# A change to a kernel

A Trainium2 kernel in raw Bass. Each change is traced through the code before it is run; then its result is given, and at the end why.

## The inputs

From the reference program:

~~~python
D_MODEL = 1024
BATCH = 1
SEQ = 512
DEPTH = 2
N_META = 16
RMS_EPS = 1e-6
GN_EPS = 64e-5
RWKV_HEADS = 12
RWKV_HEAD_DIM = 64
RWKV_DIM = RWKV_HEADS * RWKV_HEAD_DIM
DECAY_LORA = 64
AAA_LORA = 64
GATE_LORA = 128
RWKV_COLS = 3 * RWKV_DIM + DECAY_LORA + AAA_LORA + GATE_LORA
S5_DIM = D_MODEL - RWKV_DIM
S5_GROUP = 16
S5_GROUPS = S5_DIM // S5_GROUP
S5_STATE = 64
EVEN_IN = RWKV_COLS + S5_DIM
FOX_HEADS = 16
FOX_HEAD_DIM = D_MODEL // FOX_HEADS
ODD_IN = 3 * D_MODEL + FOX_HEADS
Q_BLOCK = 128
D_FF = 2816
CONV_WIDTH = 3
N_EVEN = (DEPTH + 1) // 2
N_ODD = DEPTH // 2
kernel_name = 'hybrid_rwkv7_s5_fox_convffn'
~~~

The reference program's inputs, by name, type and shape:

~~~text
x: float32 [1, 512, 1024]
meta_tokens: float32 [16, 1024]
mix_norm: float32 [2, 1024]
ffn_norm: float32 [2, 1024]
even_w_in: float32 [1, 1024, 2816]
even_w_out: float32 [1, 1024, 1024]
rwkv_mu: float32 [1, 2560]
rwkv_w0: float32 [1, 768]
rwkv_w2: float32 [1, 64, 768]
rwkv_a0: float32 [1, 768]
rwkv_a2: float32 [1, 64, 768]
rwkv_g2: float32 [1, 128, 768]
rwkv_k_k: float32 [1, 768]
rwkv_k_a: float32 [1, 768]
rwkv_r_k: float32 [1, 12, 64]
rwkv_ln_w: float32 [1, 768]
rwkv_ln_b: float32 [1, 768]
s5_a_re: float32 [1, 16, 64]
s5_a_im: float32 [1, 16, 64]
s5_log_dt: float32 [1, 16]
s5_b_re: float32 [1, 16, 64, 16]
s5_b_im: float32 [1, 16, 64, 16]
s5_c_re: float32 [1, 16, 16, 64]
s5_c_im: float32 [1, 16, 16, 64]
s5_d: float32 [1, 256]
s5_glu_w: float32 [1, 256, 256]
s5_glu_b: float32 [1, 256]
odd_w_in: float32 [1, 1024, 3088]
odd_w_out: float32 [1, 1024, 1024]
fox_b_f: float32 [1, 16]
fox_q_gain: float32 [1, 64]
fox_k_gain: float32 [1, 64]
ffn_w_up: float32 [2, 1024, 5632]
ffn_conv_w: float32 [2, 3, 5632]
ffn_conv_b: float32 [2, 5632]
ffn_w_down: float32 [2, 2816, 1024]
~~~

## The kernel

This version passes the check below. Parts that the changes do not touch are left out, as marked.

~~~python
from contextlib import ExitStack
import math
import concourse.bass as bass
from concourse import mybir
F32 = mybir.dt.float32
F32R = mybir.dt.float32r
ALU = mybir.AluOpType
ACT = mybir.ActivationFunctionType
AXX = mybir.AxisListType.X
ds = bass.ds
P = 128
D_MODEL = 1024
# ... lines 13 to 16 left out
HT = T // 2
# ... lines 18 to 20 left out
PAIRS = RWKV_DIM // P
# ... lines 22 to 24 left out
C = 64
CHUNKS = -(-T // C)
TP = CHUNKS * C
SHORT_LEVELS = max(1, (T - (CHUNKS - 1) * C - 1).bit_length() - 1)
LEVELS = 5
S5_L = 4
S5_NB = T // S5_L
G3 = 3
HEADS = (slice(0, 64), slice(64, 128))
CROSS = (HEADS, HEADS[::-1])
FOX_PAIRS = 8
TILES = [(0, N_META)] + [(t, t + P) for t in range(N_META, T, P)]
# ... lines 37 to 43 left out
MASKED = 2.0 ** 100
# ... lines 45 to 65 left out
def decoder_trunk(nc, a, out, stages=("mix0", "ffn0", "fox", "ffn1")):
    at = plan(stages)
    ctx = ExitStack()
    with ctx:
# ... lines 70 to 92 left out
        PRM = keep("PRM", N_PRM)
        IDENT = keep("IDENT", P)
# ... lines 95 to 137 left out
        ALL = z("ALL", 38, TP)
        RKV, KK, AA, SIG = ALL[:, 0:20, :], ALL[:, 20:26, :], ALL[:, 26:32, :], ALL[:, 32:38, :]
# ... lines 140 to 163 left out
        AT = z("AT", 2, PAIRS, C)
        XB = z("XB", 2, 2, 2, G3, C)
        NG = z("NG", PAIRS, C)
# ... lines 167 to 181 left out
        MQA = z("MQA", 2, PAIRS, 2, 2, C)
        BKV = z("BKV", 2, PAIRS, 3, C)
        TM = z("TM", PAIRS, C)
        SA = z("SA", PAIRS, C)
        SS0 = z("SS0", PAIRS, C)
# ... lines 187 to 220 left out
        MT = z("MT", 2)
# ... lines 222 to 237 left out
        BK = ctx.enter_context(nc.psum_tensor("BK", [P, 8, 512], F32))
        cum_dram = nc.dram_tensor("cum_dram", [16, T], F32, kind="Internal").ap()
        sems = {}
        def S(name):
            if name not in sems:
                sems[name] = ctx.enter_context(nc.semaphore(name))
            return sems[name]
# ... lines 245 to 255 left out
        def rounds(eng, n, body, first=False, last=True):
            lo, hi = (1 if first else 0), (n - 1 if last else n)
# ... lines 258 to 297 left out
        after = dict(zip(order, order[1:] + [None]))
# ... lines 299 to 305 left out
        def _(sp):
# ... lines 307 to 358 left out
            if "mix0" in stages:
# ... lines 360 to 369 left out
                for g in range(2):
                    sp.wait_ge(S(f"rec_cp{g}"), 3 * CHUNKS)
                    sp.wait_ge(S(f"state{g}"), CHUNKS - 1)
# ... lines 373 to 409 left out
        def _(po):
# ... lines 411 to 431 left out
            if "mix0" in stages:
# ... lines 433 to 502 left out
                po.memset(SS0[:, :, :], 0.0).then_inc(S("chunk_init"), 1)
# ... lines 504 to 565 left out
        def _(pe):
            def mm(o, l, r, start=True, stop=True, check=False):
                return pe.matmul(o, l, r, start=start, stop=stop, skip_group_check=check)
            def own_wait():
                pe.sem_inc(S("own_wait"), 1)
            def norm_sum(g):
                pe.wait_ge(S("sq_added"), (KD - 1) * (norm_of[g] + 1))
                for h, t in enumerate(pieces(g)):
                    x = mm(BK[:, 4 + h, 0:t.stop - t.start], ONES[:, :], SQS[g][:, 2, t])
                x.then_inc(S("sq_sum"), 1)
            def products_of(g, s, k, k0, slot, start, stop):
                xh, xl = x_in[g]
                for n, (w, x) in enumerate(((WHI, xh), (WHI, xl), (WLO, xh))):
                    for h, t in enumerate(pieces(g)):
                        last = mm(BK[:, 2 * slot + h, 0:t.stop - t.start], w[:, s, k, :], x[:, k0 + k, t],
# ... lines 581 to 608 left out
            def gemm(g):
                u0, q0, units, _ = at[g]
                if g.startswith("down"):
# ... lines 612 to 618 left out
                    rounds(pe, KD // 2, body, last=False, first=True)
                elif g.startswith("up"):
# ... lines 621 to 626 left out
                else:
# ... lines 628 to 631 left out
                    rounds(pe, units // 2, body, last=False, first=True)
            def idle_products(n):
                for _ in range(n):
                    mm(BK[:, 7, 0:P], IDENT[:, :], IDENT[:, :])
            pe.wait_ge(S("consts"), 2)
            for j in range(5):
                n = N_META if j == 0 else P
                pe.wait_ge(S(f"x_in{j}"), 16)
                for b in range(2):
                    if j:
                        pe.wait_ge(S(f"x_out{b}"), j)
                    for k in range(4):
                        x = pe.transpose(BK[:, 2 + b, P * k:P * k + n], XIN[0:n, j, P * (4 * b + k):P * (4 * b + k) + P],
                                         IDENT[0:n, 0:n])
                    x.then_inc(S(f"x_t{b}"), 1)
                if j == 3:
                    pe.wait_ge(S("prm_in"), 16 * N_PRM_ROWS)
                    pe.transpose(BK[:, 0, 0:114], PRAW[0:114, 0, :], IDENT[0:114, 0:114]).then_inc(S("prm_t"), 1)
# ... lines 650 to 652 left out
            for t in range(4):
                pe.transpose(BK[:, 1, P * t:P * t + 88], PRAW[0:88, 1 + t, :], IDENT[0:88, 0:88])
            pe.transpose(BK[:, 6, 0:8], PRAW[0:8, 5, :], IDENT[0:8, 0:8]).then_inc(S("prm_t"), 1)
            idle_products(8)
            pe.wait_ge(S("prm_cp"), 2)
            if "mix0" in stages:
# ... lines 659 to 665 left out
                def lora(j):
                    m, i = divmod(j, 2)
# ... lines 668 to 674 left out
                    for h in range(2):
                        x = mm(BK[:, 4 + h, 0:HT], W2A2[:, i, P * m:P * m + P], LOR[:, h * HT:h * HT + HT])
                    x.then_inc(S("lora_mm"), 1)
                def kk_sum(m):
# ... lines 679 to 681 left out
                    for h in range(2):
                        x = mm(BK[:, 6 + h, 0:HT], BONES[:, :], UIN[:, m % 2, h * HT:h * HT + HT])
                    x.then_inc(S("kk_sum"), 1)
                def inputs_turned():
# ... lines 686 to 688 left out
                    for n in range(2 * S5_L):
                        i, d = divmod(n, S5_L)
                        for t in range(2):
                            src = (BBM0 if d == 0 else BBM1[:, d - 1])[:, i, P * t:P * t + P]
                            c = 2 * P * (n % 2) + P * t
                            x = pe.transpose(BK[:, 4 + n // 2, c:c + P], src, IDENT[:, :])
                        x.then_inc(S("wb_t"), 1)
                for n in range(4, units):
                    i, s = divmod(n, 2)
# ... lines 698 to 706 left out
                for t in range(S5_TILES):
                    pe.wait_ge(S("ps_free"), 21 + t)
                    for i in range(2):
                        for tau in range(S5_L):
                            for q in range(4):
                                h = slice(32 * q, 32 * q + 32)
                                x = mm(BK[:, 4 - 4 * t + q, S5_NB * i:S5_NB * i + S5_NB],
# ... lines 714 to 716 left out
                pe.wait_ge(S("s5_ucp"), 2)
                for m in range(PAIRS):
                    pe.wait_ge(S("rk"), m + 1)
                    if some(m - 1):
                        pe.wait_ge(S("bonus"), m - 1)
                    for h in range(2):
                        x = mm(BK[:, 4 + 2 * (m % 2) + h, 0:HT], BONES[:, :], SIG[:, m, h * HT:h * HT + HT])
                    x.then_inc(S("bonus_mm"), 1)
                pe.wait_ge(S("s5_ucp"), 4)
                pe.wait_ge(S("c_in"), 64)
                for i in range(2):
# ... lines 728 to 764 stand in the diff
                        p = G3 * g + q
                        cols = slice(C * (G3 + q), C * (G3 + q) + C)
                        if not last:
                            for h, o in CROSS:
                                mm(BK[h, 2 + 2 * g, cols], XB[o, c % 2, g, 1, q, :], TM[o, p, :])
# ... lines 770 to 823 stand in the diff
                            for i in range(2):
                                x = mm(BK[32 * q:32 * q + 32, t, 0:P], BBM0[:, i, cols],
                                       CPW[:, 0:S5_L, i, cols], i == 0, i == 1)
                    x.then_inc(S("s5_kt"), 1)
                pe.wait_ge(S("masks"), 1)
                pe.wait_ge(S("cleared"), 7)
                pe.wait_ge(S("tilde"), 1)
                pe.wait_ge(S("bonus"), PAIRS)
                for p in range(PAIRS):
                    products(0, p)
# ... lines 834 to 866 stand in the diff
                def mean(m):
                    if some(m - 1):
                        pe.wait_ge(S("gn_d"), m - 1)
                    for h in range(2):
                        x = mm(BK[:, 4 + 2 * (m % 2) + h, 0:HT], BONES64[:, :], KK[:, m, h * HT:h * HT + HT])
                    x.then_inc(S("gn_mean"), 1)
                def variance(m):
                    pe.wait_ge(S("gn_sq"), m + 1)
                    if some(m - 1):
                        pe.wait_ge(S("gn_ln"), m - 1)
                    for h in range(2):
                        x = mm(BK[:, 2 * (m % 2) + h, 0:HT], BONES64[:, :], AA[:, m, h * HT:h * HT + HT])
                    x.then_inc(S("gn_var"), 1)
                def gate(m):
                    if m == 0:
                        pe.wait_ge(S("gn_d"), PAIRS)
                    elif m == 1:
# ... lines 884 to 886 left out
                    for h in range(2):
                        x = mm(BK[:, 6 - 4 * (m % 2) + h, 0:HT], G2[:, P * m:P * m + P], RKV[:, 19, h * HT:h * HT + HT])
                    x.then_inc(S("gate_mm"), 1)
                def states_out(t):
                    for tau in range(S5_L):
                        o = lambda r: BK[r, 4 - 4 * t + tau // 2, S5_NB * (tau % 2):S5_NB * (tau % 2) + S5_NB]
                        for sigma in range(tau + 1):
                            mm(o(slice(0, P)), KT[t][:, tau - sigma, :], UIN4[:, t, sigma, :], sigma == 0, False, check=True)
                        for i in range(2):
                            for q in range(4):
                                h = slice(32 * q, 32 * q + 32)
                                x = mm(o(h), CPW[:, tau + 1, i, P * t + 32 * q:P * t + 32 * q + 32],
# ... lines 899 to 916 left out
                for t in range(2):
                    if t:
                        pe.wait_ge(S("glu_sg"), 1)
                    for h in range(2):
                        for k in range(2):
                            x = mm(BK[:, 4 + h, 0:HT], GLW[:, k, P * t:P * t + P], UIN[:, k, h * HT:h * HT + HT],
# ... lines 923 to 932 left out
            if "fox" in stages:
                q0 = at["in1"][1]
                def qk_sum(u, b):
# ... lines 936 to 939 left out
                    for h in range(2):
                        c = slice(h * HT, h * HT + HT)
                        mm(BK[:, b + h, 0:HT], BONES64R[:, :], FSH[:, s, c], True, False)
                        x = mm(BK[:, b + h, 0:HT], BONES64R[:, :], FSL[:, s, c], False, True)
# ... lines 944 to 951 left out
                for h in range(2):
                    n = 0
                    for k in range(KD):
                        for w, x_part in ((WFH, YNH), (WFH, YNL), (WFL, YNH)):
                            x = mm(BK[0:16, 4 + h, 0:HT], w[:, k, :], x_part[:, k, h * HT:h * HT + HT],
# ... lines 957 to 959 left out
                def values(i):
# ... lines 961 to 966 left out
                    for k, (lo, n) in enumerate(TILES):
                        o = BK[:, b, P * (k - 1):P * k] if k else BK[0:N_META, b + 1, 0:P]
                        x = pe.transpose(o, QKV[:, 16 + i, lo:n], IDENT[:, :])
# ... lines 970 to 986 left out
                def scores(t):
                    i, j = divmod(t, NQ)
# ... lines 989 to 993 left out
                    lo, n = TILES[j]
                    w = n - lo
                    m = min(n, 512)
                    for e, h in enumerate(HEADS):
                        mm(BK[0:w, b + e, 0:m], QKV[h, i, lo:n], QKV[h, 8 + i, 0:m], True, False)
                    if n > m:
                        for e, h in enumerate(HEADS):
                            mm(BK[0:w, 6 + e, 496:496 + n - m], QKV[h, i, lo:n], QKV[h, 8 + i, m:n], True, False)
                    one, mask = (IDR, CMR) if j else (IDENT, CM)
                    for e in range(2):
                        x = mm(BK[0:w, b + e, lo:m], one[:, 0:w], mask[:, 0:m - lo], False, True)
                    if n > m:
                        for e in range(2):
                            x = mm(BK[0:w, 6 + e, 496:496 + n - m], one[:, 0:w], mask[:, m - lo:w], False, True)
                    x.then_inc(S("fx_s"), 1)
                def turn(t):
                    i, j = divmod(t, NQ)
# ... lines 1011 to 1014 left out
                    lo, n = TILES[j]
                    w = n - lo
                    for e in range(2):
                        pe.wait_ge(S("fx_d"), 2 * t + e + 1)
                        for k in range(j + 1):
# ... lines 1020 to 1022 left out
                            elif j < NQ - 1:
# ... lines 1024 to 1028 left out
                def mix(i, b):
# ... lines 1030 to 1036 left out
                    for k in blocks:
                        lo = max(TILES[k][0], HT * b)
# ... lines 1039 to 1072 left out
        def _(act):
# ... lines 1074 to 1076 left out
            def fn(o, i, f, **kw):
                return nc.scalar.activation(o, i, f, **kw)
            def split(g, i, s):
# ... lines 1080 to 1084 left out
                fn(WHI[:, s, 0:k, :], RAW[:, s, 0:k, :], ACT.Copy).then_inc(S("w_hi"), 1)
# ... lines 1086 to 1102 left out
            def inverse_norms(g):
# ... lines 1104 to 1106 left out
                fn(rst, banks(g, 4), ACT.Ln, scale=1.0 / D_MODEL, bias=EPS[:, 0:1]).then_inc(S("rms"), 1)
                act.wait_ge(S("rms"), 2 * n + 1)
                fn(rst, rst, ACT.Exp, scale=-0.5).then_inc(S("rms"), 1)
# ... lines 1110 to 1132 left out
            def down(g):
                h0 = h_ready[g] - KD
                def body(ii):
                    for r in range(2):
# ... lines 1137 to 1140 left out
                        elif after[g]:
# ... lines 1142 to 1145 left out
                rounds(act, KD // 2, body, first=True)
            def up(l):
# ... lines 1148 to 1153 left out
                def conv(i, s):
# ... lines 1155 to 1160 left out
                    fn(CA[:, s, t], CP[:, s, t.start + 2:T + 2], ACT.Identity, scale=PRM[:, ds(col + 4 * KF, 1)],
# ... lines 1162 to 1165 left out
                def high_part(i):
                    act.wait_ge(S("mlp_mul"), mc + i + 1)
                    fn(GH[:, ds(i, 1), t], GT[:, t].unsqueeze(1), ACT.Copy).then_inc(S("mlp_hi"), 1)
# ... lines 1169 to 1179 left out
                rounds(act, KF, body, first=True)
                conv(KF - 1, 1)
                high_part(KF - 1)
            for j in range(5):
# ... lines 1184 to 1187 left out
                fn(H[:, 4:8, t0:t0 + n], BK[:, 3, :].rearrange("p (k t) -> p k t", k=4)[:, :, 0:n], ACT.Copy)\
# ... lines 1189 to 1193 left out
            if "mix0" in stages:
# ... lines 1195 to 1204 left out
                def key_square(m):
# ... lines 1206 to 1208 left out
                    scale = PRM[:, PC_KK + m:PC_KK + m + 1]
                    fn(KK[:, m, 0:T], RKV[:, PAIRS + m, 0:T], ACT.Copy, scale=scale).then_inc(S("kk_raw"), 1)
                    fn(UIN[:, m % 2, :], RKV[:, PAIRS + m, 0:T], ACT.Square, scale=scale).then_inc(S("kk_sq"), 1)
                def shifted(n):
# ... lines 1213 to 1217 left out
                    fn(LOR[:, :] if u == 18 else RKV[:, u, 0:T], PB[:, 0, 1:T + 1], ACT.Copy, scale=OMU[:, u:u + 1])\
                        .then_inc(S("diff"), 1)
                def key_factor(m):
                    if m == 0:
                        act.wait_ge(S("kk_sum"), PAIRS)
                    elif m > 1:
                        act.wait_ge(S("k_new"), m - 1)
                    act.wait_ge(S("lora_cp"), 2 * m + 2)
                    fn(UIN[:, m % 2, :], AA[:, m, 0:T], ACT.Identity, scale=PRM[:, PC_KA + m:PC_KA + m + 1],
                       bias=OM[:, m:m + 1]).then_inc(S("k_mod"), 1)
                def rate(j):
                    m, i = divmod(j, 2)
# ... lines 1230 to 1233 left out
                def decays(m):
                    csv = CS[:, m, :].rearrange("p (c t) -> p c t", t=C)
                    fn(PP[:, m, :, 1:C + 1], csv, ACT.Exp, scale=-DECAY).then_inc(S("dec"), 1)
                    act.wait_ge(S("dec"), 2 * m + 1)
                    fn(CS[:, m, :], CS[:, m, :], ACT.Exp, scale=DECAY).then_inc(S("dec"), 1)
# ... lines 1239 to 1242 left out
                for n in range(3, 22):
# ... lines 1244 to 1263 left out
                    if n == 11:
                        act.wait_ge(S("kk_max"), PAIRS)
                        pp = SIG[:, :, 0:T]
                        fn(pp, pp, ACT.Ln, scale=LN_SHIFT).then_inc(S("kk_rn"), 1)
                        key_factor(0)
                    if n == 12:
                        act.wait_ge(S("kk_rn"), 1)
                        fn(pp, pp, ACT.Exp, scale=-0.5, bias=EPS[:, 2:3]).then_inc(S("kk_rn"), 1)
                    for m in {12: (1,), 13: (2, 3), 14: (4, 5)}.get(n, ()):
# ... lines 1273 to 1281 left out
                for b in range(S5_L):
                    act.wait_ge(S("wb_t"), 2 * b + 2)
                    fn(WBC[:, 4 * b:4 * b + 4, :].rearrange("p a b -> p (a b)"), BK[:, 4 + b, :], ACT.Copy)\
                        .then_inc(S("wb_cp"), 1)
                act.wait_ge(S("w_used"), 22)
                for t in range(S5_TILES):
                    act.wait_ge(S("s5_bum"), t + 1)
                    for i in range(2):
                        fn(U[:, i, 4 * t:4 * t + 4, 1:], BK[:, 4 - 4 * t:8 - 4 * t, S5_NB * i:S5_NB * i + S5_NB], ACT.Copy)\
                            .then_inc(S("s5_ucp"), 1)
                act.wait_ge(S("shift"), 20)
                fn(RKV[:, 19, 0:T], RKV[:, 19, 0:T], ACT.Sigmoid)
# ... lines 1294 to 1307 stand in the diff
                        fn(XB[:, c % 2, g, 1, :, :], cols(3 + 2 * g, G3), ACT.Copy, scale=-1.0).then_inc(S(f"x_up{g}"), 1)
# ... lines 1309 to 1318 stand in the diff
                        fn(SA[:, G3 * g:G3 * g + G3, :], cols(6 + g, G3), ACT.Copy).then_inc(S(f"rec_cp{g}"), 1)
                def stepped(c, g):
                    act.wait_ge(S(f"rec_mm{g}"), 3 * c + 3)
                    fn(KK[:, G3 * g:G3 * g + G3, C * c:C * c + C], cols(6 + g, G3), ACT.Copy).then_inc(S(f"rec_cp{g}"), 1)
                act.wait_ge(S("tilde"), 1)
                act.wait_ge(S("chunk_init"), 1)
                for p in range(PAIRS):
                    taken(0, p)
                for g in range(2):
                    first(0, g)
# ... lines 1329 to 1349 stand in the diff
                for g in range(2):
                    stepped(CHUNKS - 1, g)
                def squared(m):
                    act.wait_ge(S("gn_d"), m + 1)
                    fn(AA[:, m, 0:T], KK[:, m, 0:T], ACT.Square).then_inc(S("gn_sq"), 1)
                def log_variance(m):
                    act.wait_ge(S("gn_var"), m + 1)
                    fn(halves(RS6[:, m, :]), bk(2 * (m % 2), 2), ACT.Ln, bias=EPS[:, 1:2]).then_inc(S("gn_ln"), 1)
                for m in range(2):
                    squared(m)
                for m in range(PAIRS):
                    if m + 2 < PAIRS:
# ... lines 1362 to 1364 left out
                for m in range(PAIRS):
                    fn(RS6[:, m, :], RS6[:, m, :], ACT.Exp, scale=-0.5).then_inc(S("gn_rs"), 1)
                def mixed(k):
                    act.wait_ge(S("mx"), k + 1)
                    fn(ZNH[:, k, :], PT2[:, k % 2, :], ACT.Copy).then_inc(S("mx_hi"), 1)
# ... lines 1370 to 1389 left out
            if "fox" in stages:
                split("in1", 0, 1)
                inverse_norms("in1")
                def inverse_rms(i):
# ... lines 1394 to 1399 left out
                    fn(FRS[:, ds(2 * i, 2), :], FRS[:, ds(2 * i, 2), :], ACT.Exp, scale=-0.5).then_inc(S("fx_rs"), 1)
                def squares(u, s):
# ... lines 1402 to 1407 left out
                    fn(FSH[:, s, :], FSQ[:, s, :], ACT.Copy).then_inc(S("fx_sh"), 1)
# ... lines 1409 to 1415 left out
                fn(WFH[:, :, :], WF[:, :, :], ACT.Copy).then_inc(S("wf_hi"), 1)
                fn(BONES64R[:, :], BONES64[:, :], ACT.Copy)
# ... lines 1418 to 1422 left out
                fn(CUM[0:16, 1, :], CUM[0:16, 1, :], ACT.Exp, scale=-1.0).then_inc(S("f_act"), 1)
# ... lines 1424 to 1429 left out
                def values(i):
                    act.wait_ge(S("fx_vt"), i + 1)
                    b = 4 + 2 * (i % 2)
                    fn(VS[:, i, 1:NQ, :], BK[:, b, :].rearrange("p (k t) -> p k t", t=P), ACT.Copy)
                    fn(VS[0:N_META, i, 0, :], BK[0:N_META, b + 1, 0:P], ACT.Copy).then_inc(S("fx_vs"), 1)
                act.wait_ge(S("fx_const"), 1)
                fn(CMR[:, :], CM[:, :], ACT.Copy).then_inc(S("fx_const"), 1)
                fn(IDR[:, :], IDENT[:, :], ACT.Copy).then_inc(S("fx_const"), 1)
# ... lines 1438 to 1454 left out
                def exps(t):
                    i, j = divmod(t, NQ)
                    lo, n = TILES[j]
                    w = n - lo
                    if t >= BUFS:
                        act.wait_ge(S("fx_t"), t - BUFS + 1)
                    for e in range(2):
                        act.wait_ge(S("fx_mx"), 2 * t + e + 1)
                        fn(PR[0:w, t % BUFS, e, 0:n], SS[0:w, t % BUFS, e, 0:n], ACT.Exp, scale=-1.0,
                           bias=MX[0:w, j, e:e + 1], accum_out=SM[0:w, j, e:e + 1]).then_inc(S("fx_e"), 1)
                def out_pt(t):
                    i, j = divmod(t, NQ)
                    act.wait_ge(S("fx_t"), t + 1)
                    lo, n = TILES[j]
                    w = n - lo
                    if j == 0 and i:
                        act.wait_ge(S("fx_o"), i)
                    if j:
                        fn(PTT[:, :, 1:j + 1, lo:n], BK[:, 4:6, 0:P * j].rearrange("p e (k t) -> p e k t", t=P), ACT.Copy)
                    meta = BK[0:N_META, 4:6, 512 - P:512 - P + w] if j < NQ - 1 else BK[0:N_META, 6:8, HT:HT + P]
                    fn(PTT[0:N_META, :, 0, lo:n], meta, ACT.Copy).then_inc(S("fx_pt"), 1)
                def out(i):
                    act.wait_ge(S("fx_o"), i + 1)
                    fn(halves(YNH[:, i, :]), bk(6, 2), ACT.Copy).then_inc(S("ot_hi"), 1)
                exps(0)
                for t in range(FOX_TILES):
                    i, j = divmod(t, NQ)
# ... lines 1482 to 1493 left out
            for i in range(1, 8, 2):
                act.wait_ge(S("o_t"), i + 1)
                act.wait_ge(S("o_cp"), i)
                fn(OUTB[:, i // 2, 512:1024], BK[:, 5, :], ACT.Copy).then_inc(S("o_cp"), 1)
        @block.vector
        def _(ve):
# ... lines 1500 to 1583 left out
            def up(l):
# ... lines 1585 to 1593 left out
                def taken(i, s):
                    if some(uc + 2 * i + s - 1):
                        ve.wait_ge(S("conv"), uc + 2 * i + s - 1)
                    scaled(g, CP[:, s:s + 1, 2:T + 2], 2 * i + s, s)
# ... lines 1598 to 1656 left out
            if "mix0" in stages:
# ... lines 1658 to 1735 left out
                def s5_powers(lo, hi):
                    for n in range(lo, hi):
# ... lines 1738 to 1766 left out
                def new_key(m):
                    ve.wait_ge(S("k_mod"), m + 1)
                    k = RKV[:, PAIRS + m, 0:T]
                    tt(k, k, UIN[:, m % 2, :], ALU.mult).then_inc(S("k_new"), 1)
                def added_keys(m):
                    od.done(tt(AA[:, m, 0:T], AA[:, m, 0:T], KK[:, m, 0:T], ALU.mult))
                def keys_normed():
                    ve.wait_ge(S("kk_rn"), 2)
                    tt(KK[:, :, 0:T], KK[:, :, 0:T], SIG[:, :, 0:T], ALU.mult).then_inc(S("kkn"), 1)
# ... lines 1776 to 1779 left out
                def bonus_operand(m):
                    if m == 0:
                        ve.wait_ge(S("k_new"), PAIRS)
                    stt(SIG[:, m, 0:T], RKV[:, m, 0:T], PRM[:, PC_RK + m:PC_RK + m + 1], RKV[:, PAIRS + m, 0:T],
                        ALU.mult, ALU.mult).then_inc(S("rk"), 1)
                def decayed(m):
# ... lines 1786 to 1791 left out
                    r, k, a, b = RKV[:, m, :], RKV[:, PAIRS + m, :], KK[:, m, :], AA[:, m, :]
# ... lines 1793 to 1799 left out
                for n in range(3, 22):
# ... lines 1801 to 1814 left out
                    for m in {8: (0,), 9: (1, 2), 10: (3, 4), 11: (5,)}.get(n, ()):
# ... lines 1816 to 1819 left out
                    for m in {12: (0,), 13: (1, 2), 14: (3,), 15: (4, 5)}.get(n, ()):
                        new_key(m)
                    for m in {15: (0, 1), 16: (2, 3, 4, 5)}.get(n, ()):
                        added_keys(m)
                    for m in {17: (0, 1, 2, 3), 18: (4, 5)}.get(n, ()):
                        bonus_operand(m)
                    for m in {19: (0,), 20: (1,), 21: (2, 3)}.get(n, ()):
# ... lines 1827 to 1834 left out
                for m in range(PAIRS):
                    ve.wait_ge(S("bonus_mm"), m + 1)
                    tt(halves(SIG[:, m, 0:T]), bk(4 + 2 * (m % 2), 2), halves(RKV[:, 2 * PAIRS + m, 0:T]), ALU.mult)\
# ... lines 1838 to 1846 left out
                over = lambda t: t.unsqueeze(1).to_broadcast([P, G3, C])
                cols = lambda b, lo: BK[:, b, C * lo:C * lo + G3 * C].rearrange("p (q t) -> p q t", t=C)
                def products(c, p):
                    ve.wait_ge(S("ph"), PAIRS * c + p + 1)
                    if c >= 2:
                        ve.wait_ge(S(f"rec_mm{p // G3}"), 3 * (c - 1))
                    tt(MQA[:, c % 2, p], BK[:, p % 2, 0:4 * C].rearrange("p (a b t) -> p a b t", a=2, b=2),
                       MQ[:, :, :].unsqueeze(1).to_broadcast([P, 2, 2, C]), ALU.mult).then_inc(S("ph_dve"), 1)
                def first(c, g):
                    q = slice(G3 * g, G3 * g + G3)
                    ve.wait_ge(S("ph_dve"), PAIRS * c + G3 * (g + 1))
                    step(tt(AT[:, c % 2, q, :], MQA[:, c % 2, q, 0, 1, :], over(ID64[:, :]), ALU.subtract))
                    if c >= 2:
                        ve.wait_ge(S(f"rec_mm{g}"), 3 * (c - 1) - 1)
                    tt(XB[:, c % 2, g, 1, :, :], AT[:, c % 2, q, :], over(M1T[:, :]), ALU.mult).then_inc(S(f"x0{g}"), 1)
                def residue(c, n, g):
                    ve.wait_ge(S(f"t_mm{g}"), LEVELS * c + n + 1)
                    tt(TM[:, G3 * g:G3 * g + G3, :], cols(2 + 2 * g, 0), over(LVL[:, n, :]), ALU.mult)\
# ... lines 1865 to 1871 stand in the diff
                def scans(j):
                    if j == 0:
                        ve.wait_ge(S("s5_in"), 1)
                    for i in range(2):
                        u = U[:, i, j, 1:]
                        nc.vector.tensor_tensor_scan(u, MAG4[:, j:j + 1].to_broadcast([P, S5_NB]), u, 0.0,
                                                     ALU.mult, ALU.add).then_inc(S("s5_scan"), 1)
                ve.wait_ge(S("chunk_init"), 1)
                for p in range(PAIRS):
                    products(0, p)
                    if p % G3 == G3 - 1:
                        first(0, p // G3)
# ... lines 1884 to 1904 stand in the diff
                        h = slice(32 * q, 32 * q + 32)
                        ve.tensor_copy(KT[t][h, :, h], BK[h, t, 0:P].rearrange("p (d c) -> p d c", c=32))\
                            .then_inc(S("kt_cp"), 1)
                for m in range(PAIRS):
                    ve.wait_ge(S("gn_mean"), m + 1)
                    tt(halves(KK[:, m, 0:T]), halves(KK[:, m, 0:T]), bk(4 + 2 * (m % 2), 2), ALU.subtract)\
                        .then_inc(S("gn_d"), 1)
                def normed_out(m):
                    ve.wait_ge(S("gn_rs"), m + 1)
                    stt(KK[:, m, 0:T], KK[:, m, 0:T], PRM[:, PC_LNW + m:PC_LNW + m + 1], RS6[:, m, :],
                        ALU.mult, ALU.mult).then_inc(S("gn_w"), 1)
                    ve.wait_ge(S("gn_w"), m + 1)
                    stt(KK[:, m, 0:T], KK[:, m, 0:T], PRM[:, PC_LNB + m:PC_LNB + m + 1], SIG[:, m, 0:T],
# ... lines 1918 to 1925 left out
                def mixed(k):
# ... lines 1927 to 1929 left out
                    if k < PAIRS:
                        ve.wait_ge(S("gate_mm"), k + 1)
                        ve.wait_ge(S("gn_out"), k + 1)
                        tt(halves(PT2[:, k % 2, :]), halves(KK[:, k, 0:T]), bk(6 - 4 * (k % 2), 2), ALU.mult)\
# ... lines 1934 to 1963 left out
            if "fox" in stages:
# ... lines 1965 to 2000 left out
                def body(i, first=True, second=True):
                    split("in1", i, 1)
                    if first:
# ... lines 2004 to 2013 left out
                for i in range(7, 11):
                    body(i, first=i < 9, second=i < 8)
# ... lines 2016 to 2023 left out
                def maxima(t):
                    i, j = divmod(t, NQ)
                    lo, n = TILES[j]
                    w = n - lo
# ... lines 2028 to 2034 left out
                    if n > m:
                        for e in range(2):
                            od.done(nc.vector.tensor_tensor_reduce(
                                out=SS[0:w, t % BUFS, e, m:n], in0=BK[0:w, 6 + e, 496:496 + n - m], in1=bias(i, e)[0:w, m:n],
                                scale=1.0, scalar=MASKED, op0=ALU.add, op1=ALU.min, accum_out=MT[0:w, e:e + 1]))
                        od.settle()
                    for e in range(2):
                        nc.vector.tensor_tensor_reduce(
                            out=SS[0:w, t % BUFS, e, 0:m], in0=BK[0:w, b + e, 0:m], in1=bias(i, e)[0:w, 0:m],
                            scale=1.0, scalar=MT[0:w, e:e + 1] if n > m else MASKED, op0=ALU.add, op1=ALU.min,
                            accum_out=MX[0:w, j, e:e + 1]).then_inc(S("fx_mx"), 1)
                def weights(t):
                    i, j = divmod(t, NQ)
                    lo, n = TILES[j]
                    w = n - lo
# ... lines 2050 to 2058 left out
                for t in range(FOX_TILES):
                    i, j = divmod(t, NQ)
# ... lines 2061 to 2100 left out
~~~

## The check

Each version is built for the chip and then run in the instruction-level simulator with its race detector on. The run must end, and the outputs must be finite and agree with the reference within bounds. A version can fail by a data race, a semaphore race, a deadlock, NaN or inf, wrong values, a read of memory that it has not written, or a refusal by the build. The simulator fills memory that was never written with NaN and refuses most reads of bytes that still belong to an earlier tile.

## Change 1, to the kernel above

~~~diff
--- before.py
+++ after.py
@@ -728,37 +728,41 @@
                     for t in range(2):
                         x = pe.transpose(BK[:, 2, P * (2 * i + t):P * (2 * i + t) + P], CRAW[:, i, t, :, :], IDENT[:, :])
                 x.then_inc(S("wb_t"), 1)
-                def products(c, p):
+                def product_part(c, p, k):
                     t = slice(C * c, C * c + C)
                     n = PAIRS * c + p
-                    if n >= 2:
+                    if k == 0 and n >= 2:
                         pe.wait_ge(S("ph_out"), n - 1)
+                        pe.wait_ge(S("ph_dve"), n - 1)
                     b = p % 2
                     b_t, k_t, v_t = AA[:, p, t], RKV[:, PAIRS + p, t], RKV[:, 2 * PAIRS + p, t]
-                    for i, l in enumerate((b_t, k_t)):
-                        for h in HEADS:
-                            mm(BK[h, b, 2 * C * i:2 * C * i + 2 * C], l[h], ALL[h, p:p + 21:20, t])
-                    for i, l in enumerate((b_t, k_t, v_t)):
-                        for h in HEADS:
-                            x = mm(BK[h, b, 4 * C + C * i:4 * C + C * i + C], l[h], IDENT[h, h])
-                    x.then_inc(S("ph"), 1)
+                    for h in HEADS:
+                        if k < 2:
+                            x = mm(BK[h, b, 2 * C * k:2 * C * k + 2 * C], (b_t, k_t)[k][h], ALL[h, p:p + 21:20, t])
+                        else:
+                            x = mm(BK[h, b, C * (k + 2):C * (k + 3)], (b_t, k_t, v_t)[k - 2][h], IDENT[h, h])
+                    if k == 4:
+                        x.then_inc(S("ph"), 1)
+                def products(c, p, lo=0, hi=5):
+                    for k in range(lo, hi):
+                        product_part(c, p, k)
                 def transposed(c, g):
                     pe.wait_ge(S(f"x0{g}"), c + 1)
                     if c:
-                        pe.wait_ge(S(f"x_up{g}"), (LEVELS + 1) * c)
+                        pe.wait_ge(S(f"x_up{g}"), (LEVELS + 1) * (c - 1) + LEVELS)
                     for q in range(G3):
                         for h in HEADS:
                             mm(BK[h, 2 + 2 * g, C * (G3 + q):C * (G3 + q) + C], XB[h, c % 2, g, 1, q, :], IDENT[h, h])
                         for h, o in CROSS:
-                            x = mm(BK[o, 3 + 2 * g, C * (G3 + q):C * (G3 + q) + C], IDENT[h, h], XB[h, c % 2, g, 1, q, :])
+                            x = mm(BK[o, 3 + 2 * g, C * q:C * q + C], IDENT[h, h], XB[h, c % 2, g, 1, q, :])
                     x.then_inc(S(f"x_mm{g}"), 1)
-                def residue(c, n, g):
-                    pe.wait_ge(S(f"x_up{g}"), (LEVELS + 1) * c + n + 1)
-                    for q in range(G3):
-                        p = G3 * g + q
-                        for h, o in CROSS:
-                            x = mm(BK[o, 2 + 2 * g, C * q:C * q + C], AT[h, c % 2, p, :], XB[h, c % 2, g, 0, q, :])
-                    x.then_inc(S(f"t_mm{g}"), 1)
+                def residue_pair(c, n, g, q):
+                    if q == 0:
+                        pe.wait_ge(S(f"x_up{g}"), (LEVELS + 1) * c + n + 1)
+                    for h, o in CROSS:
+                        x = mm(BK[o, 2 + 2 * g, C * q:C * q + C], AT[h, c % 2, G3 * g + q, :], XB[h, c % 2, g, 0, q, :])
+                    if q == G3 - 1:
+                        x.then_inc(S(f"t_mm{g}"), 1)
                 def corrected(c, n, g, last):
                     pe.wait_ge(S(f"t_mask{g}"), LEVELS * c + n + 1)
                     for q in range(G3):
@@ -770,54 +774,62 @@
                         for h, o in CROSS:
                             x = mm(BK[o, 3 + 2 * g, cols], TM[o, p, :], XB[o, c % 2, g, 1, q, :])
                     x.then_inc(S(f"x_mm{g}"), 1)
-                def removed(c):
+                def removed_pair(c, g, q):
                     t = slice(C * c, C * c + C)
-                    for g in range(2):
+                    if q == 0:
                         if c:
                             pe.wait_ge(S(f"state{g}"), c)
                         else:
                             pe.wait_ge(S("chunk_init"), 1)
                         pe.wait_ge(S("ph_out"), PAIRS * c + G3 * (g + 1))
                         pe.wait_ge(S("ph_dve"), PAIRS * c + G3 * (g + 1))
-                        for q in range(G3):
-                            p = G3 * g + q
-                            to = lambda o: BK[o, 6 + g, C * q:C * q + C]
-                            for h, o in CROSS:
-                                mm(to(o), KK[h, p, t], SS0[h, p, :], True, False)
-                            for h, o in CROSS:
-                                x = mm(to(o), MQA[h, c % 2, p, 1, 1, :], BKV[h, c % 2, p, 2, :], False, True)
+                    p = G3 * g + q
+                    to = lambda o: BK[o, 6 + g, C * q:C * q + C]
+                    for h, o in CROSS:
+                        mm(to(o), KK[h, p, t], SS0[h, p, :], True, False)
+                    for h, o in CROSS:
+                        x = mm(to(o), MQA[h, c % 2, p, 1, 1, :], BKV[h, c % 2, p, 2, :], False, True)
+                    if q == G3 - 1:
                         x.then_inc(S(f"rec_mm{g}"), 1)
-                def solved(c, levels):
-                    for g in range(2):
+                def solved_pair(c, levels, g, q):
+                    if q == 0:
                         pe.wait_ge(S(f"rec_cp{g}"), 3 * c + 1)
                         pe.wait_ge(S(f"x_up{g}"), (LEVELS + 1) * c + levels + 1)
-                        for q in range(G3):
-                            p = G3 * g + q
-                            for h, o in CROSS:
-                                x = mm(BK[h, 6 + g, C * (G3 + q):C * (G3 + q) + C], XB[o, c % 2, g, 1, q, :], NG[o, p, :])
+                    p = G3 * g + q
+                    for h, o in CROSS:
+                        x = mm(BK[h, 6 + g, C * (G3 + q):C * (G3 + q) + C], XB[o, c % 2, g, 1, q, :], NG[o, p, :])
+                    if q == G3 - 1:
                         x.then_inc(S(f"rec_mm{g}"), 1)
-                def stepped(c, g, short):
+                def stepped_part(c, g, k):
                     t = slice(C * c, C * c + C)
+                    if k == 0:
+                        pe.wait_ge(S(f"rec_cp{g}"), 3 * c + 2)
+                    q, k = divmod(k, 5)
+                    p = G3 * g + q
+                    y = lambda h: BK[h, 6 + g, C * (G3 + q):C * (G3 + q) + C]
+                    o = lambda h: BK[h, 6 + g, C * q:C * q + C]
+                    for h in HEADS:
+                        if k == 0:
+                            mm(o(h), BKV[h, c % 2, p, 0, :], SA[h, p, :], True, False)
+                        elif k == 1:
+                            mm(o(h), BKV[h, c % 2, p, 1, :], BKV[h, c % 2, p, 2, :], False, True)
+                        elif k == 2:
+                            mm(y(h), SS0[h, p, :], RKV[h, p, t], True, False)
+                        elif k == 3:
+                            mm(y(h), SA[h, p, :], MQA[h, c % 2, p, 0, 0, :], False, False)
+                        else:
+                            x = mm(y(h), BKV[h, c % 2, p, 2, :], MQA[h, c % 2, p, 1, 0, :], False, True)
+                    if q == G3 - 1 and k == 4:
+                        x.then_inc(S(f"rec_mm{g}"), 1)
+                def last_stepped(c, g):
                     pe.wait_ge(S(f"rec_cp{g}"), 3 * c + 2)
                     for q in range(G3):
-                        p = G3 * g + q
-                        y = lambda h: BK[h, 6 + g, C * (G3 + q):C * (G3 + q) + C]
-                        o = lambda h: BK[h, 6 + g, C * q:C * q + C]
-                        if not short:
-                            for h in HEADS:
-                                mm(o(h), BKV[h, c % 2, p, 0, :], SA[h, p, :], True, False)
-                            for h in HEADS:
-                                mm(o(h), BKV[h, c % 2, p, 1, :], BKV[h, c % 2, p, 2, :], False, True)
-                        for h in HEADS:
-                            mm(y(h), SS0[h, p, :], RKV[h, p, t], True, False)
-                        for h in HEADS:
-                            mm(y(h), SA[h, p, :], MQA[h, c % 2, p, 0, 0, :], False, False)
-                        for h in HEADS:
-                            x = mm(y(h), BKV[h, c % 2, p, 2, :], MQA[h, c % 2, p, 1, 0, :], False, True)
-                    x.then_inc(S(f"rec_mm{g}"), 1)
+                        for k in range(2, 5):
+                            stepped_part(c, g, 5 * q + k)
                 def kernel_taps():
                     pe.wait_ge(S("s5_cp"), 1)
                     pe.wait_ge(S("ph_out"), PAIRS * CHUNKS)
+                    pe.wait_ge(S("ph_dve"), PAIRS * CHUNKS)
                     for t in range(S5_TILES):
                         for q in range(4):
                             cols = slice(P * t + 32 * q, P * t + 32 * q + 32)
@@ -834,33 +846,62 @@
                 pe.wait_ge(S("wb_cp"), S5_L + 2)
                 for g in range(2):
                     transposed(0, g)
+                pairs = [(g, q) for g in range(2) for q in range(G3)]
                 for c in range(CHUNKS):
                     short = c == CHUNKS - 1
                     levels = SHORT_LEVELS if short else LEVELS
-                    ahead = {} if short else {2: (0,), 3: (1, 2), 4: (3, 4)}
                     for n in range(levels):
-                        for g in range(2):
-                            residue(c, n, g)
-                        if c:
-                            if n == 0:
-                                solved(c - 1, LEVELS)
-                            elif n < 3:
-                                stepped(c - 1, n - 1, False)
-                        if short and n == 0:
-                            kernel_taps()
-                        for p in ahead.get(n, ()):
-                            products(c + 1, p)
+                        if n == 0:
+                            for g, q in pairs:
+                                residue_pair(c, n, g, q)
+                                if not short:
+                                    product_part(c + 1, (G3 * g + q) // 5, (G3 * g + q) % 5)
+                            for g, q in pairs:
+                                if c:
+                                    solved_pair(c - 1, LEVELS, g, q)
+                                if not short and G3 * g + q < 4:
+                                    product_part(c + 1, 1, 1 + G3 * g + q)
+                            if short:
+                                kernel_taps()
+                        elif n < 3:
+                            if c:
+                                for k in range(5):
+                                    stepped_part(c - 1, n - 1, k)
+                            for g, q in pairs:
+                                residue_pair(c, n, g, q)
+                                if c:
+                                    stepped_part(c - 1, n - 1, 5 + G3 * g + q)
+                            if c:
+                                for k in range(11, 15):
+                                    stepped_part(c - 1, n - 1, k)
+                        else:
+                            p = 2 * n - 4
+                            products(c + 1, p, 0, 2)
+                            for q in range(G3):
+                                residue_pair(c, n, 0, q)
+                                product_part(c + 1, p, 2 + q)
+                            for q in range(G3):
+                                residue_pair(c, n, 1, q)
+                                product_part(c + 1, p + 1, q)
+                            if n == 3:
+                                products(c + 1, p + 1, 3, 5)
+                        if n == levels - 1:
+                            for q in range(G3):
+                                removed_pair(c, 0, q)
+                                if not short and q < 2:
+                                    product_part(c + 1, PAIRS - 1, 3 + q)
                         for g in range(2):
                             corrected(c, n, g, n == levels - 1)
                     if not short:
-                        products(c + 1, PAIRS - 1)
                         transposed(c + 1, 0)
-                    removed(c)
+                    for q in range(G3):
+                        removed_pair(c, 1, q)
                     if not short:
                         transposed(c + 1, 1)
-                solved(CHUNKS - 1, SHORT_LEVELS)
+                for g, q in pairs:
+                    solved_pair(CHUNKS - 1, SHORT_LEVELS, g, q)
                 for g in range(2):
-                    stepped(CHUNKS - 1, g, True)
+                    last_stepped(CHUNKS - 1, g)
                 pe.wait_ge(S("rec_cp0"), 3 * CHUNKS)
                 pe.wait_ge(S("rec_cp1"), 3 * CHUNKS)
                 pe.wait_ge(S("kt_cp"), 8)
@@ -1294,14 +1335,17 @@
                 def taken(c, p):
                     if c >= 2:
                         act.wait_ge(S(f"rec_mm{p // G3}"), 3 * (c - 1))
-                    act.wait_ge(S("ph_dve"), PAIRS * c + p + 1)
+                    act.wait_ge(S("ph"), PAIRS * c + p + 1)
                     fn(BKV[:, c % 2, p, :, :].rearrange("p a t -> p (a t)"), BK[:, p % 2, 4 * C:7 * C], ACT.Copy)\
                         .then_inc(S("ph_out"), 1)
                 cols = lambda b, lo: BK[:, b, C * lo:C * lo + G3 * C].rearrange("p (q t) -> p q t", t=C)
                 both = lambda x: x.rearrange("p a q t -> p a (q t)")
                 def first(c, g):
                     act.wait_ge(S(f"x_mm{g}"), (LEVELS + 1) * c + 1)
-                    fn(both(XB[:, c % 2, g]), BK[:, 2 + 2 * g:4 + 2 * g, G3 * C:2 * G3 * C], ACT.Copy).then_inc(S(f"x_up{g}"), 1)
+                    at0 = 512 * (2 + 2 * g) + G3 * C
+                    turned = BK[:, :, :].rearrange("p a b -> p (a b)")[:, at0:at0 + 2 * (512 - G3 * C)]
+                    fn(both(XB[:, c % 2, g]), turned.rearrange("p (a b) -> p a b", a=2)[:, :, 0:G3 * C], ACT.Copy)\
+                        .then_inc(S(f"x_up{g}"), 1)
                 def corrected(c, n, g, last):
                     act.wait_ge(S(f"x_mm{g}"), (LEVELS + 1) * c + n + 2)
                     if last:
@@ -1309,10 +1353,9 @@
                     else:
                         fn(both(XB[:, c % 2, g]), BK[:, 2 + 2 * g:4 + 2 * g, G3 * C:2 * G3 * C], ACT.Copy,
                            scale=-1.0).then_inc(S(f"x_up{g}"), 1)
-                def removed(c):
-                    for g in range(2):
-                        act.wait_ge(S(f"rec_mm{g}"), 3 * c + 1)
-                        fn(NG[:, G3 * g:G3 * g + G3, :], cols(6 + g, 0), ACT.Copy, scale=-1.0).then_inc(S(f"rec_cp{g}"), 1)
+                def removed(c, g):
+                    act.wait_ge(S(f"rec_mm{g}"), 3 * c + 1)
+                    fn(NG[:, G3 * g:G3 * g + G3, :], cols(6 + g, 0), ACT.Copy, scale=-1.0).then_inc(S(f"rec_cp{g}"), 1)
                 def solved(c):
                     for g in range(2):
                         act.wait_ge(S(f"rec_mm{g}"), 3 * c + 2)
@@ -1329,21 +1372,23 @@
                 for c in range(CHUNKS):
                     short = c == CHUNKS - 1
                     levels = SHORT_LEVELS if short else LEVELS
-                    ahead = {} if short else {2: (0,), 3: (1, 2), 4: (3, 4)}
+                    ahead = {} if short else {1: (0, 1), 3: (2, 3)}
                     for n in range(levels):
-                        if c:
-                            if n == 0:
-                                solved(c - 1)
-                            elif n < 3:
-                                stepped(c - 1, n - 1)
+                        if c and n == 0:
+                            solved(c - 1)
+                        if n == levels - 1:
+                            removed(c, 0)
+                        for g in range(2):
+                            corrected(c, n, g, n == levels - 1)
+                        if c and n in (1, 2):
+                            stepped(c - 1, n - 1)
                         for p in ahead.get(n, ()):
                             taken(c + 1, p)
-                        for g in range(2):
-                            corrected(c, n, g, n == levels - 1)
                     if not short:
-                        taken(c + 1, PAIRS - 1)
                         first(c + 1, 0)
-                    removed(c)
+                        for p in (4, 5):
+                            taken(c + 1, p)
+                    removed(c, 1)
                     if not short:
                         first(c + 1, 1)
                 solved(CHUNKS - 1)
@@ -1865,7 +1910,7 @@
                         .then_inc(S(f"t_mask{g}"), 1)
                 def stepped(c, g):
                     q = slice(G3 * g, G3 * g + G3)
-                    ve.wait_ge(S(f"rec_cp{g}"), 3 * c + 3)
+                    ve.wait_ge(S(f"rec_mm{g}"), 3 * c + 3)
                     step(tt(SS0[:, q, :], SS0[:, q, :], cols(6 + g, 0), ALU.add))
                     tt(SS0[:, q, :], SS0[:, q, :], PCH[:, q, c:c + 1].to_broadcast([P, G3, C]), ALU.mult)\
                         .then_inc(S(f"state{g}"), 1)
@@ -1884,21 +1929,18 @@
                 for c in range(CHUNKS):
                     short = c == CHUNKS - 1
                     levels = SHORT_LEVELS if short else LEVELS
-                    ahead = {} if short else {2: (0,), 3: (1, 2), 4: (3, 4)}
+                    ahead = {} if short else {1: (0, 1), 3: (2, 3), 4: (4, 5)}
                     for n in range(levels):
                         for g in range(2):
                             residue(c, n, g)
+                        for p in ahead.get(n, ()):
+                            products(c + 1, p)
+                            if p % G3 == G3 - 1:
+                                first(c + 1, p // G3)
                         if c and n in (1, 2):
                             stepped(c - 1, n - 1)
-                        for p in ahead.get(n, ()):
-                            products(c + 1, p)
-                            if p == G3 - 1:
-                                first(c + 1, 0)
-                        if c in (3, 4) and n < 4:
-                            scans(4 * (c - 3) + n)
-                    if not short:
-                        products(c + 1, PAIRS - 1)
-                        first(c + 1, 1)
+                        if c in (5, 6) and n < 4:
+                            scans(4 * (c - 5) + n)
                 ve.wait_ge(S("s5_kt"), 1)
                 for t in range(S5_TILES):
                     for q in range(4):
~~~

### Trace

1. Diff inventory, in order.
- PE `products` is split into `product_part` k=0..4 (banks 0/1) and gains a `ph_dve` wait.
- `transposed` waits for one `x_up` fewer. Its second output moves to bank 3+2g, columns `C*q`.
- `residue`, `removed`, `solved` and `stepped` become per-pair pieces (banks 2+2g, 6+g).
- `kernel_taps` gains a `ph_dve` wait, and the PE chunk loop is reordered.
- ACT `taken` waits on `ph` instead of `ph_dve`. `first` reads a skewed view, `removed` takes g, and the loop is reordered.
- DVE `stepped` waits on `rec_mm` instead of `rec_cp`. `ahead` changes, and the scans move to chunks 5 and 6.

2. Sizes. `TILES` and the last chunk give T=528, so CHUNKS=9, TP=576 and SHORT_LEVELS = 15.bit_length()-1 = 3. LEVELS=5.

3. `product_part` addressing. k=0,1 write columns 0:128 and 128:256. k=2,3,4 write `C*(k+2)` = 256, 320, 384. The old form 4C+C*i gives the same columns. `ph` still rises once per pair, at k==4.

4. Is every part issued exactly once?
- At n=0 the six residue slots give (0,0..4) and (1,0). The solve slots 0..3 give (1,1..4).
- At n=3, p=2: `products(...,0,2)`, then 2..4, then p=3 gets 0..2 and 3,4.
- At n=4, p=4 is complete and p=5 gets 0..2. The `removed_pair` slots q=0,1 add 3 and 4.
- All 30 parts are there, in order.
- `stepped_part` covers 0..4, 5..10 and 11..14, which is 15.

5. Can PE overwrite bank 0/1 early now that ACT skips `ph_dve`? Product number n waits `ph_out >= n-1` and `ph_dve >= n-1`, so both readers of n-2 are done. `kernel_taps` waits for 54 of each before writing banks 0 and 1. Closed.

6. Product progress, middle chunk c=3.
- Product (4,0) is number 24. It needs 23 of each, which is `taken(3,4)`, issued by ACT after `first(3,0)`.
- Product (4,1) needs 24, which is `taken(3,5)`. DVE did pairs 4,5 at n=4 of chunk 2.
- Product (4,2) at n=3 needs pair 0, taken at n=1.
- Product (4,4) at n=4 needs pair 2, taken after `corrected(3,3)`. PE issued that `corrected` earlier.
- DVE's pair 5 at n=4 needs `ph`=30. PE reaches it after `removed_pair(3,0,1)`, whose `state0 >= 3` came from DVE at n=1. No cycle.

7. Reuse of MQA and BKV. Pairs 0,1 of chunk 4 wait `rec_mm0 >= 9`, the end of `stepped(2,0)`. PE issues that at n=1 before any wait on DVE's later work. Pair 3 waits `rec_mm1 >= 9`, reached at n=2. BKV reuse follows the same values.

8. Recurrence counts. Per group, `rec_mm` and `rec_cp` step 3c+1, 3c+2, 3c+3. At n=4 PE issues `removed(c,0)` before `corrected`, and ACT copies it before its own `corrected`. Then ACT runs `first(c+1,0)`, the two `taken`, and `removed(c,1)`. PE issues `transposed(c+1,0)`, then `removed_pair(c,1,q)`. The orders agree. The next solve needs `rec_cp` 3c+1 and `x_up` 6c+6, and ACT supplies both.

9. The weaker `transposed` wait. For c=1 it is `x_up >= 5`: `first` plus the four nonlast copies. Those are the last reads of bank 2+2g columns 192:384. The pending sixth copy reads only `cols(3 + 2*g, G3)`, bank 3+2g columns 192:384, while the new writes take columns 0:192. The bytes are disjoint. XB has the other parity, and its earlier solve was covered by `rec_mm >= 3*(c-1)-1` in DVE `first`.

10. The ACT `first` view. For g=0, at0 = 1024+192 = 1216 and the length is 640. Halves of 320 start at 1216 and 1536, which are bank 2 column 192 and bank 3 column 0. For g=1 they start at 2240 and 2560, bank 4 column 192 and bank 5 column 0. Each half is cut to 192. These are exactly the written areas, within 4096. Later `corrected` matmuls write bank 3+2g columns 192: with the default start=True, so nothing relied on the old place. On the first trip, bank 5 was last used by bonus work, closed by `bonus` PAIRS. Bank 3's S5 use closes with `s5_ucp` 4.

11. DVE `stepped` on `rec_mm` 3c+3. All PE reads of SS0 and SA for the group precede that increment; matmuls complete in order. DVE reads columns 0:192 and ACT reads 192:384. `removed` waits `state{g}` before rewriting 0:192. The solve that rewrites 192:384 waits `rec_cp` 3(c+1)+1, which follows ACT's stepped copy. No byte overlaps.

12. Bank sharing. Step 11 lets ACT and DVE read bank 6+g together, and the `taken` change does so in banks 0/1. Step 9 lets PE write bank 3+2g beside an ACT read. The Trainium skill's PSUM page says two engines on one bank and quadrant collide on silicon even at disjoint columns, reads included. This is a genuine hardware hazard. The printed lines do not settle whether the simulator's detector works per bank or per byte. The attention code also packs score tails (496:), the meta block (264:392) and mix output into banks 6/7, but its waits are left out, so it decides nothing.

13. Accumulation groups. `o(h)` opens at k=0 and closes at k=1, and `y(h)` runs k=2..4. The interleaved matmuls go to banks 2/4 or 0/1, and `removed_pair` closes its group inside one call. No foreign start clears an open group in its bank.

14. Last chunk, c=8, levels=3. At n=2 PE issues `stepped(7,1)`, then `removed(8,0)`, which needs `state0 >= 8` from DVE n=1. `removed(8,1)` needs `state1 >= 8` from DVE n=2. DVE's step waits only on `rec_mm1` 24, already issued. `solved(8,3)` waits `x_up` 52 = 48+4. `last_stepped` runs k=2..4 and its final part increments at q=2, k=4. `state` totals 8, as SP expects.

15. Scans. Eight still run, j=0..7, in chunks 5 and 6, before `kernel_taps` at chunk 8. Their consumer lines are left out; no printed wait makes an earlier chunk need them.

16. Weighing. Counts, byte ranges, accumulation and progress all close. The riskiest access is the transposed write into bank 3+2g beside ACT's last read; disjoint columns `C * q` against `cols(3 + 2*g, G3)` close it by bytes but not by bank. The change separates the bytes deliberately and adds the waits that the bytes need. The forecast is a pass, with a bank-level race report as the main alternative.

Verdict before the run: it passes the check (chance of passing: 62 in 100).

### Result

The version failed with a data race.

~~~text
PsumBankConflict: PSUM bank conflict (core 0): Activation READ(BK) and the earlier DVE READ(BK) both use PSUM bank 0, partitions 0-31, and nothing orders them: the earlier instruction is DVE instruction #238 and engine Activation is only synchronized with DVE instructions through #235.
Prior Instruction I-11760 : DVE TensorTensor wait:S[ph]>=1 out=[dt.float32@MQA_118_set:[[3072, 128], [1, 256]]] in=[dt.float32@BK_set:[[4096, 128], [1, 256]], dt.float32@MQ_116_set:[[128, 128], [0, 2], [1, 128]]] op=AluOpType.mult  update:S[ph_dve]++1
Current Instruction I-9508 : ACT Activation wait:S[ph]>=1 out=[dt.float32@BKV_119_set:[[2304, 128], [1, 192]]] in=[dt.float32@BK_set+256:[[4096, 128], [1, 192]], 0, 1, 0] func=ActivationFunctionType.Copy  update:S[ph_out]++1
~~~

## Trying a fix

Step 12 found this: `taken`, waiting only for `ph` >= 1, reads bank 0 columns 256:448 beside DVE's `products` read of 0:256 (DVE #238; Activation knows #235). Order by bank: restore `ph_dve`, and likewise DVE `stepped`'s `rec_cp` and `transposed`'s full `x_up` count.

~~~diff
--- before.py
+++ after.py
@@ -750,5 +750,5 @@
                     pe.wait_ge(S(f"x0{g}"), c + 1)
                     if c:
-                        pe.wait_ge(S(f"x_up{g}"), (LEVELS + 1) * (c - 1) + LEVELS)
+                        pe.wait_ge(S(f"x_up{g}"), (LEVELS + 1) * c)
                     for q in range(G3):
                         for h in HEADS:
@@ -1336,5 +1336,5 @@
                     if c >= 2:
                         act.wait_ge(S(f"rec_mm{p // G3}"), 3 * (c - 1))
-                    act.wait_ge(S("ph"), PAIRS * c + p + 1)
+                    act.wait_ge(S("ph_dve"), PAIRS * c + p + 1)
                     fn(BKV[:, c % 2, p, :, :].rearrange("p a t -> p (a t)"), BK[:, p % 2, 4 * C:7 * C], ACT.Copy)\
                         .then_inc(S("ph_out"), 1)
@@ -1911,5 +1911,5 @@
                 def stepped(c, g):
                     q = slice(G3 * g, G3 * g + G3)
-                    ve.wait_ge(S(f"rec_mm{g}"), 3 * c + 3)
+                    ve.wait_ge(S(f"rec_cp{g}"), 3 * c + 3)
                     step(tt(SS0[:, q, :], SS0[:, q, :], cols(6 + g, 0), ALU.add))
                     tt(SS0[:, q, :], SS0[:, q, :], PCH[:, q, c:c + 1].to_broadcast([P, G3, C]), ALU.mult)\
~~~

Each shared bank now passes from one engine to the next: DVE then ACT in 0/1, ACT then DVE in 6+g, ACT then PE in 3+2g. The new risk is a cycle. ACT's `stepped` follows only `corrected`, whose masks DVE writes first; DVE issues pairs 0 and 1 before its own step; `x_up` 6c comes from an earlier ACT copy. No cycle appears. A hidden fault in left-out consumers of the moved scans is the main doubt. Chance of passing: 86 in 100.

The patched version passed the check.

The run confirms that the `ph_dve` wait removes the reported conflict; the patched version was not run on a chip. This is a cure. It gives up three overlaps and keeps the reordered loops. The `rec_cp` and `x_up` hunks were not tested alone, so the run does not prove either needed; the bank rule asks for both. "follows only `corrected`" is false: `stepped` also waits for `rec_mm`, and `removed(8,0)` precedes it at n=2 of the last chunk. PE's added `ph_dve` waits are now redundant, since `ph_out` implies them.

## Why change 1 failed

Two engines that touch one PSUM bank on the same partitions need an order between them, even when both read and their columns are disjoint. The message supplies that rule. Before the change, `taken` waited for DVE's `ph_dve`, which kept ACT behind DVE's read.

A chip would be harmed when the reads overlap: the Trainium skill's PSUM page measured `PSUM_COLLISION`, status 1004, and mostly wrong data.

The trace in hindsight. The forecast was wrong. Step 12 found the hazard, then said that the printed lines do not settle whether the detector works per bank. Step 16 forecast a pass on byte ranges although it noted that disjoint columns do not close the access by bank. The run settled it: the check works by bank and partitions. It stopped at `taken`, not at the write into bank 3+2g that step 16 called the riskiest access.

The kernel before the change pointed the same way. Its `taken` waited on `ph_dve` although it reads neither MQA nor DVE's columns. Its DVE `stepped` waited on `rec_cp` 3c+3 although ACT's `stepped` writes only KK, which DVE's does not read. Bank order explains both waits, and the change removed them. The first had a second use: PE's `products` waited only for `ph_out`, so it also kept PE's rewrite behind DVE's read, and for that the change gave PE its own `ph_dve` wait.

Steps 9 and 11 closed on "The bytes are disjoint" and "No byte overlaps", which is the wrong test for PSUM. Both places are likely further conflicts, and the patched version orders both. Step 5 checked only PE's rewrite against the two readers, never reader against reader. The 30 product parts of step 4 and the view offsets of step 10 hold.

To carry over. When a change moves or weakens a wait between two engines that touch PSUM, or moves one of their accesses, test every pair by bank and 32-partition quadrant, read against read included. Disjoint columns close nothing, and a wait with no data dependency may be there only to keep two engines off one bank.
